# A change to a kernel

A Trainium2 kernel in raw Bass. Each change is traced through the code before it is run; then its result is given, and at the end why.

## The inputs

From the reference program:

~~~python
D_MODEL = 1024
BATCH = 1
SEQ = 512
DEPTH = 1
CHUNK = 64
N_HEADS = D_MODEL // 128
HEAD_DIM = 64
ATT_W = N_HEADS * HEAD_DIM
Q_BLOCK = 128
CONV_C = D_MODEL // 2
CONV_K = 31
PEER_HEADS = 8
PEER_DK = 128
PEER_DHALF = PEER_DK // 2
N_KEYS = 128
N_EXPERTS = N_KEYS * N_KEYS
PEER_TOPK = 16
PEER_BLOCK = 128
ALPHA = (2.0 * DEPTH) ** 0.25
BETA = (8.0 * DEPTH) ** -0.25
LN_EPS = 1e-5
SPLIT_SIZES = (ATT_W, ATT_W, ATT_W, N_HEADS, CONV_C, CONV_C, D_MODEL, D_MODEL)
IN_WIDTH = int(sum(SPLIT_SIZES))
kernel_name = "hybrid_fox_conformer_peer_block"
_drawn_inputs = setup_inputs
def setup_inputs(seed: int = 0) -> dict:
    key = jax.random.key(seed)
    ks = jax.random.split(key, 24)
    f32 = jnp.float32
    nrm = lambda k, shp: jax.random.normal(k, shp, f32)
    L, D = DEPTH, D_MODEL
    return {
        "x": nrm(ks[0], (BATCH, SEQ, D)),
        "c": nrm(ks[1], (BATCH, D)),
        "w_mod": nrm(ks[2], (L, D, 6 * D)) * (0.5 * D ** -0.5),
        "b_mod": nrm(ks[3], (L, 6 * D)) * 0.02,
        "w_in": nrm(ks[4], (L, D, IN_WIDTH)) * D ** -0.5,
        "b_f": jax.random.uniform(ks[5], (L, N_HEADS), f32, 1.0, 5.0),
        "conv_w": nrm(ks[6], (L, CONV_K, CONV_C)) * CONV_K ** -0.5,
        "conv_b": nrm(ks[7], (L, CONV_C)) * 0.02,
        "conv_ln_g": 1.0 + 0.02 * nrm(ks[8], (L, CONV_C)),
        "conv_ln_b": 0.02 * nrm(ks[9], (L, CONV_C)),
        "w_attn_out": nrm(ks[10], (L, ATT_W, D)) * (ATT_W ** -0.5 * BETA),
        "w_conv_out": nrm(ks[11], (L, CONV_C, D)) * (CONV_C ** -0.5 * BETA),
        "w_out": nrm(ks[12], (L, D, D)) * (D ** -0.5 * BETA),
        "ln1_g": 1.0 + 0.02 * nrm(ks[13], (L, D)),
        "ln1_b": 0.02 * nrm(ks[14], (L, D)),
        "peer_wq": nrm(ks[15], (L, D, PEER_HEADS * PEER_DK)) * D ** -0.5,
        "peer_sub_keys": nrm(ks[16], (L, 2, N_KEYS, PEER_DHALF)) * PEER_DHALF ** -0.5,
        "peer_u": nrm(ks[17], (L, N_EXPERTS, D)) * D ** -0.5,
        "peer_v": nrm(ks[18], (L, N_EXPERTS, D)) * BETA,
        "ln2_g": 1.0 + 0.02 * nrm(ks[19], (L, D)),
        "ln2_b": 0.02 * nrm(ks[20], (L, D)),
    }
def setup_inputs(seed=0):
    import zlib
    import numpy as np
    out = dict(_drawn_inputs(seed))
    spreads = {}
    factors = {'conv_b': 3.061, 'conv_ln_g': 3.967, 'conv_ln_b': 4.261, 'ln2_g': 2.835, 'ln2_b': 2.949}
    for name, (base, spread) in spreads.items():
        noise = np.random.default_rng([zlib.crc32(name.encode()), seed]).standard_normal(out[name].shape)
        drawn = base * np.exp(spread * noise) if base else spread * noise
        out[name] = __import__('jax').numpy.asarray(drawn.astype(out[name].dtype))
    for name, factor in factors.items():
        out[name] = (out[name] * factor).astype(out[name].dtype)
    return out
~~~

## The kernel

This version passes the check below. Parts that the changes do not touch are left out, as marked.

~~~python
from contextlib import ExitStack
import concourse.bass as bass
from concourse import mybir
F32 = mybir.dt.float32
F32R = mybir.dt.float32r
I32 = mybir.dt.int32
U32 = mybir.dt.uint32
ALU = mybir.AluOpType
ACT = mybir.ActivationFunctionType
AX = mybir.AxisListType.X
P = 128
D = 1024
T = 512
KD = D // P
TT = T // P
# ... lines 16 to 19 left out
CC = 512
CT = CC // P
TAPS = 31
PH = 8
NK = 128
TOPK = 16
# ... lines 26 to 29 left out
HALF = D // 2
Q0, K0, F0, V0, C0, G0 = 0, 4, 8, 9, 13, 21
Y0, O0, W0, NBLK = 37, 45, 53, 61
RAW = 4
SPL = 3
STREAM = [("mod", 0), ("mod", 8), ("mod", 1), ("mod", 9), ("w", 0), ("mod", 2), ("w", 1), ("mod", 10), ("w", 2)]
# ... lines 36 to 41 left out
AT_STREAM = {e: s for s, e in enumerate(STREAM)}
# ... lines 43 to 46 left out
TD = TT - 1
TN = TD * P
TB = 32
NTB = TN // TB
TOK = 4
WIDE = 8
NBT = P // TOK
NG = CH // GR
# ... lines 55 to 75 stand in the diff
        base = (nc.sbuf_base + 31) // 32 * 32
        def sb(name, shape, dt, kb):
            return nc.alloc_sbuf_tensor_at(name, shape, dt, offset=base + int(kb * KB))
        def sem(name):
            return ctx.enter_context(nc.semaphore(name))
        bank = [ctx.enter_context(nc.psum_tensor(f"bank{i}", [P, 512], F32)) for i in range(8)]
        act_hi = sb("act_hi", [P, KD, T], F32R, 0)
        act_lo = sb("act_lo", [P, KD, T], F32R, 16)
# ... lines 84 to 113 left out
        x2s = sb("x2s", [P, D], F32, 100)
        sc2 = sb("sc2", [P, 2 * PH, NK], F32, 112)
# ... lines 116 to 122 stand in the diff
        wf = sb("wf", [P, 2, TN], F32, 84)
        vhi = sb("vhi", [P, VR, HALF], F32R, 104)
        vlo = sb("vlo", [P, VR, HALF], F32R, 112)
        eh = sb("eh", [P, GR, TN], F32R, 120)
        el = sb("el", [P, GR, TN], F32R, 132)
        vraw = sb("vraw", [P, VR, HALF], F32, 144)
# ... lines 129 to 140 left out
        def small(name, shape, dt):
            n = 4
            for s in shape[1:]:
                n *= s
            t = nc.alloc_sbuf_tensor_at(name, shape, dt, offset=base + cur[0])
            cur[0] += (n + 31) // 32 * 32
            return t
        ident = small("ident", [P, P], F32)
        iota = small("iota", [P, NK], F32)
# ... lines 150 to 152 left out
        convw = small("convw", [P, CT, TAPS], F32)
        convv = small("convv", [P, 3, CT], F32)
        bf = small("bf", [HEADS, 1], F32)
        stats = small("stats", [P, TT, 2, 6], F32)
        mv = small("mv", [P, TT, 2], F32)
        sq = small("sq", [P, 4, TT], F32)
        att_s = small("att_s", [P, 4, TT], F32)
        idxN = small("idxN", [P, SLOTS], I32)
# ... lines 161 to 166 stand in the diff
        sv = sb("sv", [P, PH, 2, TOPK], F32, 105)
        si = sb("si", [P, PH, 2, TOPK], U32, 106)
        sif = sb("sif", [P, PH, 2, TOPK], F32, 107)
        cv = sb("cv", [P, PH, TOPK], F32, 108)
        pos = sb("pos", [P, PH, TOPK], U32, 108.5)
        posf = sb("posf", [P, PH, TOPK], F32, 109)
        sel = sb("sel", [P, 2, PH, TOPK], F32, 109.5)
        gsum = sb("gsum", [P, 2, PH], F32, 110.5)
        selI = sb("selI", [P, 2, P], I32, 111)
# ... lines 176 to 182 stand in the diff
        x_in = [sem(f"x_in{t}") for t in range(TT)]
        c_in = sem("c_in")
# ... lines 185 to 226 left out
        conv_mm = sem("conv_mm")
# ... lines 228 to 246 left out
        sc_mm = sem("sc_mm")
        sc_read = sem("sc_read")
        gate_sub = sem("gate_sub")
        gate_exp = sem("gate_exp")
        sel_r = sem("sel_r")
        eq_r = sem("eq_r")
        eqm_r = sem("eqm_r")
        xs_mm = sem("xs_mm")
        xs_r = sem("xs_r")
# ... lines 256 to 261 stand in the diff
        gel_out = [sem(f"gel_out{i}") for i in range(2)]
        back_in = [sem(f"back_in{i}") for i in range(3)]
        ug_in = [sem(f"ug_in{i}") for i in range(RING)]
# ... lines 265 to 269 left out
        vg_in = [sem(f"vg_in{i}") for i in range(RING)]
# ... lines 271 to 293 left out
            def link(self, ins):
                self.n += 1
                ins.then_inc(self.s, 1)
                self.eng.wait_ge(self.s, self.n)
        def need(eng, s, value):
            if value > 0:
                eng.wait_ge(s, value)
# ... lines 301 to 327 left out
                else:
                    pe.wait_ge(z_act, by_act.index(m) + 1)
# ... lines 330 to 338 stand in the diff
        block = ctx.enter_context(nc.Block())
        @block.sync
        def _(sp):
            sp.dma_start(cs[:], cb.broadcast_to([P, D])).then_inc(c_in, 16)
            for s in range(RAW):
                sp.dma_start(raw[:, s, :], w_modt[STREAM[s][1]]).then_inc(raw_in[s], 16)
                sp.dma_start(xres[:, s, :], x[s * P:(s + 1) * P, :]).then_inc(x_in[s], 16)
            for dst, src in ((bmod[:], b_modc), (bf[:], b_fc), (convw[:], conv_wc), (convv[:], conv_vec)):
                sp.dma_start(dst, src).then_inc(small_in, 16)
            def stream(s):
                kind, n = STREAM[s]
                if s >= RAW:
                    sp.wait_ge(raw_free, s - RAW + 1)
                sp.dma_start(raw[:, s % RAW, :], w_modt[n] if kind == "mod" else wblk[n]).then_inc(raw_in[s % RAW], 16)
            s_f = AT_STREAM[("w", C0 + 2)]
            for s in range(RAW, s_f):
                stream(s)
            sp.wait_ge(f_ready, 1)
# ... lines 357 to 364 stand in the diff
                             keys_t[side]).then_inc(small_in, 16)
            def load_u(c):
                vector, pool_own = low_before(c - RAW + 1)
                need(sp, u_lo, vector)
                need(sp, u_lo_pool, pool_own)
                sp.dma_start(raw[:, c % RAW, :], u_t[c]).then_inc(u_in[c % RAW], 16)
            def load_v(g, k, half):
                n, c = half * GR + k, chunk(GR * g + k)
                need(sp, v_lo, 16 * g + n - VR + 1)
                src = v_half[c, half]
                sp.dma_start(vraw[:, n % VR, :], src).then_inc(v_in[n % VR], 16)
            sp.wait_ge(raw_free, len(STREAM))
            def store_gel(m):
                sp.wait_ge(gel_r, 4 * m + 4)
                sp.dma_start(gel_dram[m], gelz[:, m % 2 * 4:m % 2 * 4 + 4, :]).then_inc(gel_out[m % 2], 16)
# ... lines 380 to 383 left out
            def load_g(q):
                need(sp, w_mul, 4 * q - 4)
                c = chunk(4 * q)
                sp.dma_start(gring[:, q % 2], gates_dram[:, :, c:c + 4, :].rearrange("b p i t -> p b i t")
                             ).then_inc(g_in[q % 2], 16)
            def load_back(pr):
                m = chunk(2 * pr) // 4
                sp.wait_ge(u_mm, CH)
                sp.wait_ge(w_mul, 2 * pr - 4)
                sp.wait_ge(gel_out[m % 2], 16 * (m // 2 + 1))
# ... lines 394 to 400 stand in the diff
                load_v(0, k, 0)
            for c in range(PRE, PRE + RAW):
# ... lines 403 to 422 left out
            for g in range(NG):
                if g == ROW_GROUP:
                    sp.wait_ge(x1_out, 16)
                    sp.dma_start(xfin[:, 0:TD, :], x1_dram[1:TT].rearrange("t p d -> p t d")).then_inc(x1_in, 16)
                    sp.dma_start(xfin[:, TD, :], x1_dram[0]).then_inc(x1_in, 16)
                    for i in range(2):
                        sp.dma_start(rows2[:, 1 + i, :], rows[2 + i:3 + i].broadcast_to([P, D])).then_inc(fin_in, 16)
# ... lines 430 to 434 left out
            for i, t in enumerate((TD, 0, 1)):
                sp.wait_ge(y_p, i + 1)
                r = (t + 1) % TT * P
                sp.dma_start(out[r:r + P, :], xfin[:, t, :]).then_inc(y_out, 16)
            for half in range(2):
                sp.wait_ge(y_r, half + 1)
                cut = slice(half * HALF, (half + 1) * HALF)
                sp.dma_start(out[TD * P:TT * P, cut], xfin[:, TD - 1, cut]).then_inc(y_out, 16)
            sp.wait_ge(y_out, 16 * (TT + 1))
        @block.gpsimd
        def _(pool):
            ch = Chain(pool, pch)
            ch.link(nc.gpsimd.memset(ident[:], 0.0))
            ch.link(nc.gpsimd.affine_select(out=ident[:], in_=ident[:], compare_op=ALU.not_equal, fill=1.0,
# ... lines 449 to 454 stand in the diff
            nc.gpsimd.memset(ka[DH:DH + 2, :, :], 1.0).then_inc(const_r, 1)
            pool.wait_ge(const_r, 1)
            pool.wait_ge(xa_r, 2)
            ch.link(nc.gpsimd.memset(mask[:], 0.0))
            nc.gpsimd.affine_select(out=mask[:], in_=mask[:], compare_op=ALU.is_ge, fill=NEG,
                                    base=T - P, pattern=[[-1, T]], channel_multiplier=1).then_inc(mask_r, 1)
# ... lines 461 to 466 left out
            for k in range(1, TAPS):
                ch.link(nc.gpsimd.tensor_scalar(ptmp[:], hc[:, i, k:k + T], convw[:, i, k:k + 1], None, ALU.mult))
                ch.link(nc.gpsimd.tensor_tensor(conv[:, i, :], conv[:, i, :], ptmp[:], ALU.add))
# ... lines 470 to 472 left out
                pool.dma_start(xres[:, t, :], x[t * P:(t + 1) * P, :]).then_inc(x_again, 16)
            for i in range(2):
# ... lines 475 to 480 stand in the diff
            pool.wait_ge(row_in, 32)
            for i, t in enumerate((3, 2)):
                pool.wait_ge(xa_r, 3 + i)
                gain_bias(xres, outg, rows1, t).then_inc(x1_p, 1)
            pool.wait_ge(x1_p, 2)
            pool.wait_ge(x1_r, 2)
# ... lines 487 to 493 stand in the diff
                    in_offset=bass.IndirectOffsetOnAxis(ap=idxN[:, j:j + 1], axis=0)).then_inc(ug_in[j % RING], 16)
            def low_u(c):
# ... lines 496 to 512 stand in the diff
                    pool.wait_ge(dot_r, SLOTS - RING + n + 1)
                else:
                    pool.wait_ge(quad_mm, (n - RING) // 4 + 1)
                pool.indirect_dma_start(
                    out=ring[:, n % RING, :], out_offset=None, in_=v_tab,
                    in_offset=bass.IndirectOffsetOnAxis(ap=idxT[:, tok:tok + 1], axis=0)).then_inc(vg_in[n % RING], 16)
            pool.wait_ge(fin_in, 32)
            for i, t in enumerate((TD, 0, 1)):
                pool.wait_ge(xa_r, 6 + i + 1)
                nc.gpsimd.tensor_tensor(xfin[:, t, :], acc[:, t, :], rows2[:, 2, :], ALU.add).then_inc(y_p, 1)
        @block.scalar
        def _(act):
# ... lines 525 to 656 left out
            for n in range(W0, NBLK):
# ... lines 658 to 661 left out
                if n == W0:
                    act.wait_ge(xs_mm, 1)
                    for half in range(2):
                        nc.scalar.activation(x2s[:, half * HALF:(half + 1) * HALF], bank[2 + half][:, :],
                                             ACT.Copy).then_inc(xs_r, 1)
# ... lines 667 to 670 left out
            def gelu(c):
                m = c // 4
                act.wait_ge(u_mm, c + 1)
                if c >= PRE:
                    act.wait_ge(w_mul, c - PRE + 1)
# ... lines 676 to 678 left out
            def ahead(c):
                if c:
# ... lines 681 to 690 stand in the diff
                nc.scalar.activation(stage[:, s, :, t0:t0 + TOK].rearrange("p i t -> p t i"),
                                     bank[2 + b % 2][:, :].rearrange("p (t i) -> p t i", t=TOK),
# ... lines 693 to 721 stand in the diff
            def part_v(g, n, last=False):
                act.wait_ge(v_in[n % VR], 16 * (4 * g + n // VR + 1))
                before = v_before(n, last)
                if before is not None:
                    need(act, v_mm, 16 * g + before + 1)
                hi_slot, _ = v_slot(n, last)
                nc.scalar.activation(hi_slot, vraw[:, n % VR, :], ACT.Copy).then_inc(v_hi, 1)
            for j in range(FILL):
# ... lines 730 to 736 stand in the diff
                    part_v(0, j - 5)
            gelu(PRE - 1)
            def group(g, last=False):
                for k in range(GR):
                    if k == 0:
                        part_w(GR * g + GR - 1, GR - 1)
                    c = PRE + GR * g + k
# ... lines 744 to 752 left out
                if g == W_GROUP:
                    act.wait_ge(dot_r, SLOTS)
# ... lines 755 to 774 left out
        def _(dve):
# ... lines 776 to 781 left out
            def entry():
                s = done[0]
                kind, n = STREAM[s]
# ... lines 785 to 797 left out
            def scales(last, roots, between=lambda: None, shift=True, ts=slice(0, TT), meanwhile=None):
# ... lines 799 to 803 left out
                nc.vector.tensor_scalar(sq[:, 0, ts], mv[:, ts, 1], EPS, None, ALU.add).then_inc(var_r, 1)
# ... lines 805 to 846 left out
            for kd in range(KD + 1):
                if kd < KD:
# ... lines 849 to 851 left out
                    both = modc[:, kd:kd + 9:8]
                    nc.vector.tensor_tensor(both, both, bmod[:, kd:kd + 9:8], ALU.add).then_inc(mod_r, 1)
# ... lines 854 to 856 left out
            for n in range(G0):
                if n > 1:
                    until(n + 2)
                if n == F0:
                    dve.wait_ge(blk_mm, n + 1)
                    nc.vector.tensor_scalar(frow[:, 2, :], bank[z_bank[n]][0:HEADS, :], bf[:, 0:1], None,
                                            ALU.add).then_inc(f_log, 1)
# ... lines 864 to 949 left out
            dve.wait_ge(conv_mm, 1)
# ... lines 951 to 954 left out
            dve.wait_ge(conv_mm, 2)
            nc.vector.tensor_scalar(rbc[:, 0, :], bank[5][:, :], EPS, None, ALU.add).then_inc(conv_v, 1)
# ... lines 957 to 974 left out
            for j in range(4):
# ... lines 976 to 978 left out
                for r in range(2):
                    nc.vector.tensor_tensor(ga[:, 2 * j + r, :], ga[:, 2 * j + r, :], gb[:, 2 * j + r, :],
                                            ALU.add).then_inc(m_raw, 1)
                for r in range(2):
                    m = 2 * j + r
                    dve.wait_ge(a_hi, KD + m + 1)
# ... lines 985 to 997 left out
            def gate_bank(t, half):
# ... lines 999 to 1001 left out
                else:
                    dve.wait_ge(blk_mm, O0 + 4 * half + 4)
# ... lines 1004 to 1053 left out
            def low_u(c):
                if on_pool(c):
                    return
                dve.wait_ge(u_hi, c + 1)
                nc.vector.tensor_tensor(wlo[:, c % SPL, :], raw[:, c % RAW, :],
                                        whi[:, c % SPL, :].bitcast(F32), ALU.subtract).then_inc(u_lo, 1)
            def dot(j):
                dve.wait_ge(ug_in[j % RING], 16 * (j // RING + 1))
                nc.vector.scalar_tensor_tensor(out=ring[:, j % RING, :], in0=ring[:, j % RING, :], scalar=1.0,
                                               in1=x2s[:], op0=ALU.mult, op1=ALU.mult,
                                               accum_out=own_a[:, j:j + 1]).then_inc(dot_r, 1)
            dots = iter(range(SLOTS))
            def best(lists, top, idx, spare, between, free=None):
# ... lines 1067 to 1105 stand in the diff
                        shape = [P, PH, na, nb]
                        last = nc.vector.tensor_tensor(
                            dst[:, :, off:off + na * nb].rearrange("p h (a b) -> p h a b", b=nb),
                            src[:, :, 0, a:a + na].unsqueeze(3).broadcast_to(shape),
# ... lines 1110 to 1121 stand in the diff
                                        ALU.subtract).then_inc(gate_sub, 1)
                def compare(h):
                    shape = [P, TOPK, NCAND]
                    nc.vector.tensor_tensor(eq[:, h % 2], posf[:, h, :].unsqueeze(2).broadcast_to(shape),
# ... lines 1126 to 1132 stand in the diff
                compare(0)
# ... lines 1134 to 1160 stand in the diff
                link(nc.vector.tensor_copy(selI[:, 0, :], bank[2][:, 0:P]))
                link(nc.vector.tensor_scalar(selI[:, 1, :], selI[:, 0, :], NK - 1, None, ALU.bitwise_and))
                link(nc.vector.tensor_scalar(selI[:, 0, :], selI[:, 0, :], NK.bit_length() - 1, None,
# ... lines 1164 to 1174 stand in the diff
                                             ALU.is_equal))
                nc.vector.tensor_tensor(row[:, 0], selT[:, 1, part].unsqueeze(2).broadcast_to(shape), keys_of,
# ... lines 1177 to 1205 stand in the diff
                if g < BESIDE:
                    dve.wait_ge(gel_r, c + 1)
                    src = gelz[:, c % PS, :]
                else:
                    dve.wait_ge(back_in[pr % 3], 16 * ((pr - BESIDE * GR // 2) // 3 + 1))
                    src = gback[:, pr % 3, c % 2, :]
# ... lines 1212 to 1226 left out
            def wait_sum(g, half, t):
                if t < TD - 1 or (g == NG - 1 and half == 1):
                    dve.wait_ge(pv_mm, 2 * (TD - 1) * g + (TD - 1) * half + t + 1)
                else:
                    dve.wait_ge(v_mm, 16 * g + GR * half + GR)
            def add(g, half, first):
                for t in range(TD):
# ... lines 1234 to 1236 left out
                    src = pv_bank(g, half, t)[:, :]
                    if first:
                        nc.vector.tensor_copy(dst, src).then_inc(pv_add, 1)
                    else:
                        nc.vector.tensor_tensor(dst, dst, src, ALU.add).then_inc(pv_add, 1)
            def residual(t, half):
                cut = slice(half * HALF, (half + 1) * HALF)
                dve.wait_ge(pv_add, 2 * TD * (NG - 2))
# ... lines 1245 to 1252 left out
            def gated_sum(g, t, half):
                cut = slice(half * HALF, (half + 1) * HALF)
                dve.wait_ge(pv_add, 2 * TD * g + TD * half + t + 1)
# ... lines 1256 to 1271 left out
            def group(g, first=False, last=False):
# ... lines 1273 to 1310 left out
                for k in range(GR):
# ... lines 1312 to 1319 left out
                    if g == W_GROUP and k == 1:
                        dve.wait_ge(own_gel, 1)
                        nc.vector.tensor_tensor(own_a[:], own_a[:], own_g[:], ALU.mult).then_inc(own_w, 1)
# ... lines 1323 to 1330 left out
                    if g == W_GROUP and k > 5:
                        for i in (2 * k - 12, 2 * k - 11):
                            part = slice(i * QUAD, (i + 1) * QUAD)
                            nc.vector.tensor_tensor(wz[:, part, :],
                                                    wT[:, part].unsqueeze(2).broadcast_to([P, QUAD, QUAD]),
                                                    eye[:], ALU.mult).then_inc(wz_r, 1)
                if last:
                    for t in range(TD):
# ... lines 1339 to 1349 stand in the diff
                if j >= 5:
                    low_v(0, j - 5)
# ... lines 1352 to 1360 left out
            for half in range(2):
                finished(xfin, acc, rows2, TD - 1, slice(half * HALF, (half + 1) * HALF)).then_inc(y_r, 1)
        @block.tensor
        def _(pe):
# ... lines 1365 to 1384 left out
            def low_ready(n):
                pe.wait_ge(raw_free, AT_STREAM[("w", n)] + 1)
# ... lines 1387 to 1488 left out
            last.then_inc(conv_mm, 1)
# ... lines 1490 to 1494 left out
            last.then_inc(conv_mm, 1)
# ... lines 1496 to 1508 left out
            for half in range(2):
                for b in range(4):
                    if half == 0:
                        pe.wait_ge(a_lo, KD + 2 * b + 2)
# ... lines 1513 to 1523 left out
            pe.wait_ge(u_raw, 2 * KD)
# ... lines 1525 to 1532 left out
            def first_product(c, kds=range(KD)):
                if kds[0] == 0:
                    if on_pool(c):
                        pe.wait_ge(u_lo_pool, low_before(c + 1)[1])
                    else:
                        pe.wait_ge(u_lo, low_before(c + 1)[0])
                    need(pe, gel_r, c - 1)
                for kd in kds:
                    w = slice(kd * P, (kd + 1) * P)
                    last = three(bank[c % 2][:, 0:TN], whi[:, c % SPL, w], wlo[:, c % SPL, w],
# ... lines 1543 to 1600 stand in the diff
                pe.wait_ge(w_lo, GR * g + k + 1)
                for t in range(TD):
                    if k == 0:
                        need(pe, pv_add, 2 * TD * (g - 1) + TD * half + t + 1)
# ... lines 1605 to 1610 left out
            def quad(i):
                if i == 0:
                    pe.wait_ge(wz_r, 4)
                    pe.wait_ge(pv_add, 2 * TD * V_GROUP)
                for j in range(4):
                    n = 4 * i + j
                    pe.wait_ge(vg_in[n % RING], 16 * (n // RING + 1))
# ... lines 1618 to 1623 left out
            def beside(g, half, k):
                r = g - V_GROUP
                four = 0 <= r < 2
                first = 4 * r if r < 2 else 8 + 3 * (r - 2)
                if 0 <= r and (k in (3, 7) if half == 0 or four else k == 4):
                    i = first + 2 * half + (k == 7)
                    if i < QUAD:
                        quad(i)
            def group(g, last=False):
                for k in range(GR):
# ... lines 1634 to 1636 left out
                    if g == ROW_GROUP and k == 2:
                        pe.wait_ge(pv_add, 2 * TD * g)
# ... lines 1639 to 1642 left out
                if not last:
                    for k in range(GR):
                        second_product(g, k, 1)
                        if g == W_GROUP and k == 3:
                            pe.wait_ge(own_w, 1)
                            pe.wait_ge(gel_r, CH)
                            nc.tensor.transpose(bank[0][:, 0:P], own_a[:], ident[:]).then_inc(wT_mm, 1)
# ... lines 1650 to 1653 left out
            for t in range(TD):
                c = slice(t * P, (t + 1) * P)
                pe.wait_ge(pv_add, 2 * TD * (g - 1) + TD + t + 1)
# ... lines 1657 to 1662 left out
def kernel(**inputs):
# ... lines 1664 to 1675 left out
    gates = cbc + CC
# ... lines 1677 to 1708 left out
~~~

## The check

Each version is built for the chip and then run in the instruction-level simulator with its race detector on. The run must end, and the outputs must be finite and agree with the reference within bounds. A version can fail by a data race, a semaphore race, a deadlock, NaN or inf, wrong values, a read of memory that it has not written, or a refusal by the build. The simulator fills memory that was never written with NaN and refuses most reads of bytes that still belong to an earlier tile.

## Change 1, to the kernel above

~~~diff
--- before.py
+++ after.py
@@ -55,21 +55,33 @@
 SLOTS = PH * TOPK
 RING = 8
 QUAD = 32
-PRE_S, PRE_L, FILL = 14, 8, 8
-SPILL = TT * PRE_S + TD * PRE_L
+ORDER = (1, 2, 3, 0)
+STEPS = (16, 16, 24, 24)
+S_AT = (0, 16, 32, 56)
+FILL = 8
+SPILL = sum(STEPS)
 BESIDE = (CH - SPILL) // GR
 PRE = SPILL + FILL
 PS = 8
 VR = 4
-DOT_L = 0
-DOT_F = (1, 1, 1, 1, 1, 1, 1, 1)
+DOT_F = (0, 1, 1, 1, 1, 1, 1, 2)
 DOT_G = (3, 3, 3, 3, 3, 3, 3, 3)
-SEARCHING = (0, 1, 2, 3, 4, 5, 7)
+SEARCHING = ((0, 1, 2, 3, 4, 5, 7), (0, 1, 2, 3, 4, 5, 7), (4, 5, 7, 8), (4, 5, 7, 8))
+LOWS = ((1, 1, 1, 1, 1, 1, 1, 1, 1, 1, 1, 1, 1, 1, 1, 1, 0), (1, 2, 1, 3, 1, 2, 1, 1, 1, 2, 1, 2, 1, 2, 1, 2, 0))
+ONES = (0, 2, 0, 2, 0, 1, 1, 1, 1, 1, 1, 1, 1, 1, 1, 1, 1)
+LAID = TD - 1
+BUFS = 4
+SEL_UNIT, GATE_LEAD = 12, 4
+GATE_UNIT = [KD * GATE_LEAD + b * KD * (STEPS[2] - GATE_LEAD) // NBT for b in range(NBT)]
+EXP_STEP = (10, 10, 16, 16)
+SCATTERS = ((1,) * 6 + (13,), (1, 1, 1, 45), (1, 1, 1, 1))
+ZERO_AT = 2
 W_GROUP = BESIDE - 2
 V_GROUP = W_GROUP + 1
 ROW_GROUP = NG - 4
 assert len(DOT_F) == FILL and len(DOT_G) == GR
-assert TD * DOT_L * PRE_L + sum(DOT_F) + sum(DOT_G) * V_GROUP == SLOTS
+assert sum(DOT_F) + sum(DOT_G) * V_GROUP == SLOTS
+assert [sum(n) for n in LOWS] == [STEPS[0], STEPS[2]] and sum(ONES) * WIDE == P
 def build(nc, x, cb, b_modc, w_modt, wblk, b_fc, conv_wc, conv_vec, keys_t, u_t, u_tab, v_tab, rows, out):
     with ExitStack() as ctx:
         KB = 1024
@@ -116,7 +128,10 @@
         stage = sb("stage", [P, 2, NK, TB], F32, 120)
         eq = sb("eq", [P, 2, TOPK, NCAND], F32, 192)
         selT = sb("selT", [P, 3, P], F32, 199)
-        one = [sb(f"one{i}", [P, 2, WIDE, NK], F32, kb) for i, kb in enumerate((184, 112))]
+        one = [sb(f"one{i}", [P, 2, WIDE, NK], F32, 152 + 8 * i) for i in range(BUFS)]
+        selS = sb("selS", [P, SLOTS], I32, 190)
+        selW = sb("selW", [P, SLOTS], F32, 190.5)
+        zeros = sb("zeros", [P, HALF], F32, 132)
         ring = sb("ring", [P, RING, D], F32, 152)
         acc = sb("acc", [P, TT, D], F32, 184)
         gring = sb("gring", [P, 2, NTB, 4, TB], F32, 72)
@@ -161,6 +176,8 @@
         idxT = small("idxT", [P, P], I32)
         own_g = small("own_g", [P, SLOTS], F32)
         own_a = small("own_a", [P, SLOTS], F32)
+        tokI = small("tokI", [P, 2], I32)
+        tokF = small("tokF", [P, 3], F32)
         assert cur[0] <= nc.sbuf_usable_end - base, cur[0]
         mask = sb("mask", [P, T], F32, 85.5)
         keys = sb("keys", [P, 2 * NK], F32, 104)
@@ -176,7 +193,8 @@
         cand = sb("cand", [P, PH, NCAND], F32, 184)
         cand2 = sb("cand2", [P, PH, NCAND], F32, 186)
         ecand = sb("ecand", [P, PH, NCAND], F32, 188)
-        gates_dram = nc.dram_tensor("gates_by_key", [NTB, P, NK, TB], F32, kind="Internal").ap()
+        gates_flat = nc.dram_tensor("gates_by_key", [NTB * P * NK * TB, 1], F32, kind="Internal").ap()
+        gates_dram = gates_flat.rearrange("(b p i t) o -> b p i (t o)", p=P, i=NK, t=TB)
         gel_dram = nc.dram_tensor("gelu_ahead", [SPILL // 4, P, 4, TN], F32, kind="Internal").ap()
         x1_dram = nc.dram_tensor("x_after_first", [TT, P, D], F32, kind="Internal").ap()
         small_in = sem("small_in")
@@ -256,6 +274,9 @@
         selT_mm = sem("selT_mm")
         selT_sb = sem("selT_sb")
         one_r = sem("one_r")
+        zero_r = sem("zero_r")
+        zero_out = sem("zero_out")
+        gate_add = sem("gate_add")
         gt_mm = sem("gt_mm")
         gt_sb = sem("gt_sb")
         stage_out = [sem(f"stage_out{i}") for i in range(2)]
@@ -330,9 +351,8 @@
         def tri(q):
             return P * q * (q + 1) // 2
         v_half = v_tab.rearrange("(c e) (h d) -> c h e d", e=P, h=2)
-        S_AT = (0, PRE_S, 2 * PRE_S, 3 * PRE_S + PRE_L)
         def on_pool(c):
-            return any(c - c0 - 2 in SEARCHING for c0 in S_AT)
+            return any(c - c0 - 2 in steps for c0, steps in zip(S_AT, SEARCHING))
         def low_before(c):
             theirs = sum(on_pool(i) for i in range(c))
             return c - theirs, theirs
@@ -357,8 +377,16 @@
             for h in range(HEADS):
                 sp.dma_start(qa[DH:DH + 1, h, :], frow[h:h + 1, 0, :]).then_inc(aug_in, 16)
                 sp.dma_start(ka[DH + 1:DH + 2, h, :], frow[h:h + 1, 1, :]).then_inc(aug_in, 16)
+            first_zero = AT_STREAM[("w", O0 + ZERO_AT)]
             for s in range(s_f, len(STREAM)):
                 stream(s)
+                z = s - first_zero
+                if z == 0:
+                    sp.wait_ge(zero_r, 1)
+                if 0 <= z < 2 * (P // TB):
+                    part = gates_dram[z // 2, :, z % 2 * (NK // 2):(z % 2 + 1) * (NK // 2), :]
+                    sp.dma_start(part.rearrange("p (a i) t -> p a (i t)", a=4),
+                                 zeros[:].unsqueeze(1).broadcast_to([P, 4, HALF])).then_inc(zero_out, 16)
             sp.wait_ge(const_r, 2)
             for side in range(2):
                 sp.dma_start(keys[side * DH:(side + 1) * DH, side * NK:(side + 1) * NK],
@@ -394,7 +422,8 @@
                 sp.dma_start(gback[:, pr % 3], gel_dram[m, :, 2 * (pr % 2):2 * (pr % 2) + 2, :]
                              ).then_inc(back_in[pr % 3], 16)
             for i in range(2):
-                sp.wait_ge(stage_out[i], 16 * (NTB // 2))
+                sp.wait_ge(stage_out[i], 16 * (LAID * NBT // 16))
+            sp.wait_ge(gate_add, 16 * SLOTS)
             for i in range(2):
                 load_g(i)
             for k in range(VR):
@@ -449,6 +478,7 @@
                                             base=0, pattern=[[-1, P]], channel_multiplier=1))
             nc.gpsimd.iota(iota[:], pattern=[[1, NK]], base=0, channel_multiplier=0,
                            allow_small_or_imprecise_dtypes=True)
+            nc.gpsimd.iota(tokI[:], pattern=[[0, 2]], base=0, channel_multiplier=1)
             nc.gpsimd.memset(consts[:], 1.0 / CC)
             ch.link(nc.gpsimd.memset(hc[:, :, 0:TAPS - 1], 0.0))
             ch.link(nc.gpsimd.memset(qa[DH:DH + 2, :, :], 1.0))
@@ -475,6 +505,8 @@
                 pool.dma_start(rows1[:, 1 + i, :], rows[i:i + 1].broadcast_to([P, D])).then_inc(row_in, 16)
             pool.wait_ge(blk_mm, O0)
             nc.gpsimd.memset(keys[:], 0.0).then_inc(const_r, 1)
+            pool.wait_ge(conv_mm, 2)
+            nc.gpsimd.memset(zeros[:], 0.0).then_inc(zero_r, 1)
             def gain_bias(dst, src, rows_of, t):
                 ch.link(nc.gpsimd.tensor_tensor(src[:, t, :], src[:, t, :], rows_of[:, 1, :], ALU.mult))
                 return nc.gpsimd.tensor_tensor(dst[:, t, :], src[:, t, :], rows_of[:, 2, :], ALU.add)
@@ -487,7 +519,8 @@
             pool.dma_start(x1_dram.rearrange("t p d -> p t d"), xres[:]).then_inc(x1_out, 16)
             def gather(j):
                 if j == 0:
-                    pool.wait_ge(sel_r, 1)
+                    pool.wait_ge(sel_r, TT)
+                    pool.wait_ge(gt_mm, NBT * LAID)
                 need(pool, dot_r, j - RING + 1)
                 pool.indirect_dma_start(
                     out=ring[:, j % RING, :], out_offset=None, in_=u_tab,
@@ -496,17 +529,29 @@
                 pool.wait_ge(u_hi, c + 1)
                 nc.gpsimd.tensor_tensor(wlo[:, c % SPL, :], raw[:, c % RAW, :], whi[:, c % SPL, :].bitcast(F32),
                                         ALU.subtract).then_inc(u_lo_pool, 1)
-            issued = 0
-            for t in range(TT):
-                for i in SEARCHING:
-                    low_u(S_AT[t] + i + 2)
-                if t > 1 and DOT_L:
-                    for j in range(issued, DOT_L * PRE_L * (t - 1) + RING):
-                        gather(j)
-                    issued = DOT_L * PRE_L * (t - 1) + RING
-            for j in range(issued, SLOTS):
+            def scatter(n):
+                if n == 0:
+                    pool.wait_ge(sel_r, 1)
+                    pool.wait_ge(zero_out, 16 * 2 * (P // TB))
+                if n % TOPK == 0:
+                    need(pool, gate_add, 16 * n)
+                pool.indirect_dma_start(
+                    out=gates_flat, out_offset=bass.IndirectOffsetOnAxis(ap=selS[:, n:n + 1], axis=0),
+                    in_=selW[:, n:n + 1], in_offset=None, compute_op=ALU.add).then_inc(gate_add, 16)
+            for i in SEARCHING[0]:
+                low_u(S_AT[0] + i + 2)
+            scattered = 0
+            for s in range(1, TT):
+                for i, count in zip(SEARCHING[s], SCATTERS[s - 1]):
+                    low_u(S_AT[s] + i + 2)
+                    for n in range(scattered, scattered + count):
+                        scatter(n)
+                    scattered += count
+            for n in range(scattered, SLOTS):
+                scatter(n)
+            for j in range(SLOTS):
                 gather(j)
-            pool.wait_ge(selT_sb, 1)
+            pool.wait_ge(selT_sb, TT - 1)
             for n in range(P):
                 tok = n % 4 * QUAD + n // 4
                 if n < RING:
@@ -681,10 +726,12 @@
                     gelu(c - 1)
                 if c + 2 < CH:
                     part_u(c + 2)
-            def gates(t, b):
-                n = NBT * (t - 1) + b
+            def gates(l, b):
+                n = NBT * l + b
                 blk, t0 = n // (TB // TOK), b % (TB // TOK) * TOK
                 s = blk % 2
+                if n == 0:
+                    act.wait_ge(zero_out, 16 * 2 * (P // TB))
                 if t0 == 0 and blk > 1:
                     act.wait_ge(stage_out[s], 16 * (blk // 2))
                 act.wait_ge(gt_mm, n + 1)
@@ -693,29 +740,21 @@
                                      ACT.Copy).then_inc(gt_sb, 1)
                 if t0 == TB - TOK:
                     act.wait_ge(gt_sb, n + 1)
-                    act.dma_start(gates_dram[blk], stage[:, s]).then_inc(stage_out[s], 16)
-            def selecting(t, c0):
-                for j in range(PRE_S):
-                    ahead(c0 + j)
-                    if j == 9:
-                        act.wait_ge(gate_sub, t + 1)
+                    act.dma_start(gates_dram[P // TB + blk], stage[:, s]).then_inc(stage_out[s], 16)
+            def selecting(s):
+                for j in range(STEPS[s]):
+                    ahead(S_AT[s] + j)
+                    if j == EXP_STEP[s]:
+                        act.wait_ge(gate_sub, s + 1)
                         nc.scalar.activation(sel[:, 1, :, :], cv[:], ACT.Exp).then_inc(gate_exp, 1)
-            def laying(t, c0):
-                for b in range(NBT):
-                    if b % 4 == 0:
-                        ahead(c0 + b // 4)
-                    gates(t, b)
+                    if s >= TT - LAID:
+                        for b in range(NBT):
+                            if GATE_UNIT[b] // KD == j:
+                                gates(s - TT + LAID, b)
             part_u(0)
             part_u(1)
-            selecting(0, 0)
-            c0 = PRE_S
-            for t in range(1, TT):
-                selecting(t, c0)
-                c0 += PRE_S
-                if t > 1:
-                    laying(t - 1, c0)
-                    c0 += PRE_L
-            laying(TT - 1, c0)
+            for s in range(TT):
+                selecting(s)
             def part_w(c, k):
                 act.wait_ge(w_mul, c + 1)
                 nc.scalar.activation(eh[:, k, :], wf[:, k % 2, :], ACT.Copy).then_inc(w_hi, 1)
@@ -730,7 +769,7 @@
                 ahead(SPILL + j)
                 if j == 4:
                     for i in range(2):
-                        act.wait_ge(stage_out[i], 16 * (NTB // 2))
+                        act.wait_ge(stage_out[i], 16 * (LAID * NBT // 16))
                 if j >= 4:
                     part_w(j - 4, j - 4)
                 if j >= 5:
@@ -1067,39 +1106,53 @@
                 for o, v in zip(top, lists):
                     last = nc.vector.max(o[:, 0:8], v)
                 link(last)
-                between()
+                between(1)
                 for o, v, i in zip(top, lists, idx):
                     nc.vector.max_index(i[:, 0:8], o[:, 0:8], v)
-                between()
+                between(2)
                 for o, v, w in zip(top, lists, spare):
                     last = nc.vector.match_replace(w, o[:, 0:8], v, NEG)
                 link(last)
                 if free is not None:
                     nc.vector.nop().then_inc(free, 1)
-                between()
+                between(3)
                 for o, w in zip(top, spare):
                     last = nc.vector.max(o[:, 8:16], w)
                 link(last)
-                between()
+                between(4)
                 for o, w, i in zip(top, spare, idx):
                     last = nc.vector.max_index(i[:, 8:16], o[:, 8:16], w)
                 link(last)
-                between()
+                between(5)
             both = [(h, s) for h in range(PH) for s in range(2)]
             heads = range(PH)
-            def select(t, c0):
-                split = [0]
-                def ahead():
-                    if split[0] < PRE_S:
-                        low_u(c0 + split[0] + 2)
-                        split[0] += 1
-                ahead()
-                dve.wait_ge(sc_mm, t + 1)
-                best([bank[4 + h // 2][:, (h % 2) * 256 + s * NK:(h % 2) * 256 + (s + 1) * NK] for h, s in both],
-                     [sv[:, h, s, :] for h, s in both], [si[:, h, s, :] for h, s in both],
-                     [sc2[:, 2 * h + s, :] for h, s in both], ahead, sc_read)
+            def select(s):
+                t = ORDER[s]
+                lays = s - TT + LAID
+                made = [0, 0]
+                def beside(point):
+                    if lays >= 0 and point == 1:
+                        transposed(s - 1)
+                    lows, ones = LOWS[lays >= 0][point], ONES[point] if lays >= 0 else 0
+                    for i in range(max(lows, ones)):
+                        if i < lows:
+                            low_u(S_AT[s] + made[0] + 2)
+                            made[0] += 1
+                        if i < ones:
+                            one_hots(lays, made[1])
+                            made[1] += 1
+                beside(0)
+                dve.wait_ge(sc_mm, s + 1)
+                best([bank[4 + h // 2][:, (h % 2) * 256 + e * NK:(h % 2) * 256 + (e + 1) * NK] for h, e in both],
+                     [sv[:, h, e, :] for h, e in both], [si[:, h, e, :] for h, e in both],
+                     [sc2[:, 2 * h + e, :] for h, e in both], beside, sc_read)
                 link(nc.vector.tensor_copy(sif[:], si[:]))
-                link(nc.vector.tensor_scalar(sif[:, :, 0, :], sif[:, :, 0, :], float(NK), None, ALU.mult))
+                if s == 0:
+                    nc.vector.tensor_scalar(sif[:, :, 0, :], sif[:, :, 0, :], float(TB), None, ALU.mult)
+                    link(nc.vector.tensor_scalar(sif[:, :, 1, :], sif[:, :, 1, :], float(NK * TB), tokF[:, 2:3],
+                                                 ALU.mult, ALU.add))
+                else:
+                    link(nc.vector.tensor_scalar(sif[:, :, 0, :], sif[:, :, 0, :], float(NK), None, ALU.mult))
                 for src, dst in ((sv, cand), (sif, ecand)):
                     off = 0
                     for a, na, nb in RECTS:
@@ -1110,12 +1163,10 @@
                             src[:, :, 1, 0:nb].unsqueeze(2).broadcast_to(shape), ALU.add)
                         off += na * nb
                 link(last)
-                while split[0] < 7:
-                    ahead()
+                beside(6)
                 best([cand[:, h, :] for h in heads], [cv[:, h, :] for h in heads],
-                     [pos[:, h, :] for h in heads], [cand2[:, h, :] for h in heads], lambda: None)
-                while split[0] < 8:
-                    ahead()
+                     [pos[:, h, :] for h in heads], [cand2[:, h, :] for h in heads], lambda point: None)
+                beside(7)
                 nc.vector.tensor_copy(posf[:], pos[:])
                 link(nc.vector.tensor_copy(gsum[:, 1, :], cv[:, :, 0]))
                 nc.vector.tensor_tensor(cv[:], cv[:], gsum[:, 1, :].unsqueeze(2).broadcast_to([P, PH, TOPK]),
@@ -1126,7 +1177,7 @@
                                             iota[:, 0:NCAND].unsqueeze(1).broadcast_to(shape),
                                             ALU.is_equal).then_inc(eq_r, 1)
                 def numbered(h):
-                    dve.wait_ge(eq_r, 8 * t + (h + 1))
+                    dve.wait_ge(eq_r, 8 * s + (h + 1))
                     nc.vector.tensor_tensor(eq[:, h % 2], eq[:, h % 2],
                                             ecand[:, h, :].unsqueeze(1).broadcast_to([P, TOPK, NCAND]),
                                             ALU.mult).then_inc(eqm_r, 1)
@@ -1134,27 +1185,29 @@
                 compare(1)
                 numbered(0)
                 for h in heads:
-                    ahead()
+                    beside(8 + h)
                     if h + 1 < PH:
                         numbered(h + 1)
-                    dve.wait_ge(eqm_r, 8 * t + (h + 1))
+                    dve.wait_ge(eqm_r, 8 * s + (h + 1))
                     link(nc.vector.tensor_reduce(sel[:, 0, h, :], eq[:, h % 2], AX, ALU.add))
                     if h + 2 < PH:
                         compare(h + 2)
-                dve.wait_ge(gate_exp, t + 1)
+                beside(16)
+                dve.wait_ge(gate_exp, s + 1)
                 link(nc.vector.tensor_reduce(gsum[:, 0, :], sel[:, 1, :, :], AX, ALU.add))
                 link(nc.vector.reciprocal(gsum[:, 1, :], gsum[:, 0, :]))
-                to = sel[:, 1, :, :] if t else own_g[:].rearrange("p (h k) -> p h k", k=TOPK)
+                weights = {0: selW, TT - 1: own_g}
+                numbers = {0: selS, TT - 1: idxN}
+                to = weights[s][:].rearrange("p (h k) -> p h k", k=TOPK) if s in weights else sel[:, 1, :, :]
                 last = nc.vector.tensor_tensor(to, sel[:, 1, :, :],
                                                gsum[:, 1, :].unsqueeze(2).broadcast_to([P, PH, TOPK]), ALU.mult)
-                if t == 0:
-                    last = nc.vector.tensor_copy(idxN[:].rearrange("p (h k) -> p h k", k=TOPK), sel[:, 0, :, :])
+                if s in numbers:
+                    link(last)
+                    last = nc.vector.tensor_copy(numbers[s][:].rearrange("p (h k) -> p h k", k=TOPK), sel[:, 0, :, :])
                 last.then_inc(sel_r, 1)
-                while split[0] < PRE_S:
-                    ahead()
-            def transposed(t):
-                dve.wait_ge(selT_mm, t + 1)
-                if t == 0:
+            def transposed(s):
+                dve.wait_ge(selT_mm, s)
+                if ORDER[s] == 0:
                     nc.vector.tensor_copy(idxT[:], bank[2][:, 0:P]).then_inc(selT_sb, 1)
                     return
                 nc.vector.tensor_copy(selT[:, 2, :], bank[2][:, P:2 * P])
@@ -1164,11 +1217,13 @@
                                              ALU.logical_shift_right))
                 link(nc.vector.tensor_copy(selT[:, 0:2, :], selI[:]))
                 nc.vector.nop().then_inc(selT_sb, 1)
-            def one_hots(t, o):
+            def one_hots(l, o):
                 shape = [P, WIDE, NK]
-                n = P // WIDE * (t - 1) + o
-                need(dve, gt_mm, 2 * n - 2)
-                row = one[o % 2]
+                n = P // WIDE * l + o
+                if n == 0:
+                    dve.wait_ge(xs_r, 2)
+                need(dve, gt_mm, 2 * (n - BUFS) + 2)
+                row = one[n % BUFS]
                 part = slice(o * WIDE, (o + 1) * WIDE)
                 keys_of = iota[:].unsqueeze(1).broadcast_to(shape)
                 link(nc.vector.tensor_tensor(row[:, 1], selT[:, 0, part].unsqueeze(2).broadcast_to(shape), keys_of,
@@ -1177,29 +1232,15 @@
                                         ALU.is_equal)
                 nc.vector.tensor_tensor(row[:, 1], row[:, 1], selT[:, 2, part].unsqueeze(2).broadcast_to(shape),
                                         ALU.mult).then_inc(one_r, 1)
-            def laying(t, c0):
-                one_hots(t, 0)
-                for o in range(P // WIDE):
-                    if o + 1 < P // WIDE:
-                        one_hots(t, o + 1)
-                    if o % 2 == 1:
-                        low_u(c0 + o // 2 + 2)
-                        for _ in range(DOT_L):
-                            dot(next(dots))
+            nc.vector.tensor_scalar(tokI[:, 1:2], tokI[:, 1:2], TB.bit_length() - 1, None, ALU.logical_shift_right)
+            link(nc.vector.tensor_scalar(tokI[:, 0:1], tokI[:, 0:1], TB - 1, None, ALU.bitwise_and))
+            link(nc.vector.tensor_copy(tokF[:, 0:2], tokI[:]))
+            link(nc.vector.tensor_scalar(tokF[:, 2:3], tokF[:, 1:2], float(P * NK * TB), tokF[:, 0:1],
+                                         ALU.mult, ALU.add))
             low_u(0)
             low_u(1)
-            select(0, 0)
-            transposed(0)
-            dve.wait_ge(xs_r, 2)
-            c0 = PRE_S
-            for t in range(1, TT):
-                select(t, c0)
-                c0 += PRE_S
-                if t > 1:
-                    laying(t - 1, c0)
-                    c0 += PRE_L
-                transposed(t)
-            laying(TT - 1, c0)
+            for s in range(TT):
+                select(s)
             def weigh(g, k):
                 n = GR * g + k
                 c, q, pr = chunk(n), n // 4, n // 2
@@ -1339,11 +1380,14 @@
                         last_sum(t, 0)
             for j in range(FILL):
                 low_u(SPILL + j + 2)
+                if j == 1:
+                    transposed(TT - 1)
                 for _ in range(DOT_F[j]):
                     dot(next(dots))
                 if j == 4:
                     for i in range(2):
-                        dve.wait_ge(stage_out[i], 16 * (NTB // 2))
+                        dve.wait_ge(stage_out[i], 16 * (LAID * NBT // 16))
+                    dve.wait_ge(gate_add, 16 * SLOTS)
                 if j >= 4:
                     weigh(0, j - 4)
                     low_w(0, j - 4)
@@ -1543,58 +1587,55 @@
                                  act_hi[:, kd, P:T], act_lo[:, kd, P:T], kd == 0, kd == KD - 1)
                 if kds[-1] == KD - 1:
                     last.then_inc(u_mm, 1)
-            def retrieval_scores(t):
-                need(pe, sc_read, t)
+            def retrieval_scores(s):
+                t = ORDER[s]
+                need(pe, sc_read, s)
                 for h in range(PH):
                     last = mm(bank[4 + h // 2][:, (h % 2) * 256:(h % 2 + 1) * 256], qT[:, h, t * P:(t + 1) * P],
                               keys[:], start=True, stop=True)
                 last.then_inc(sc_mm, 1)
-            def sel_T(t):
-                pe.wait_ge(sel_r, t + 1)
+            def sel_T(s):
+                pe.wait_ge(sel_r, s + 1)
                 pe.wait_ge(xs_r, 2)
-                need(pe, selT_sb, t)
-                need(pe, gt_sb, NBT * (t - 1))
-                for r in range(2):
-                    if t or r == 0:
-                        last = nc.tensor.transpose(bank[2][:, r * P:(r + 1) * P],
-                                                   sel[:, r, :, :].rearrange("p h k -> p (h k)"), ident[:])
+                need(pe, selT_sb, s - 1)
+                need(pe, gt_sb, NBT * (s - TT + LAID))
+                for r in range(2 if ORDER[s] else 1):
+                    src = sel[:, r, :, :].rearrange("p h k -> p (h k)")
+                    last = nc.tensor.transpose(bank[2][:, r * P:(r + 1) * P], src, ident[:])
                 last.then_inc(selT_mm, 1)
-            def token_gates(t, b):
-                n = NBT * (t - 1) + b
+            def token_gates(l, b):
+                n = NBT * l + b
                 pe.wait_ge(one_r, n // 2 + 1)
                 need(pe, gt_sb, n - 1)
                 if b == 0:
-                    pe.wait_ge(selT_sb, t + 1)
-                row = one[n // 2 % 2]
+                    pe.wait_ge(selT_sb, l + 1)
+                row = one[n // 2 % BUFS]
                 for j in range(TOK):
                     i = n % 2 * TOK + j
                     last = mm(bank[2 + b % 2][:, j * NK:(j + 1) * NK], row[:, 0, i, :], row[:, 1, i, :],
                               start=True, stop=True)
                 last.then_inc(gt_mm, 1)
-            def selecting(t, c0):
-                for j in range(PRE_S):
-                    first_product(c0 + j)
-                    if j == PRE_S // 2 and t + 1 < TT:
-                        retrieval_scores(t + 1)
-            def laying(t, c0):
-                for b in range(NBT):
-                    token_gates(t, b)
-                    first_product(c0 + b // 4, range(b % 4 * 2, b % 4 * 2 + 2))
+            def selecting(s):
+                lays = s - TT + LAID
+                for unit in range(STEPS[s] * KD):
+                    if lays >= 0:
+                        if unit == SEL_UNIT:
+                            sel_T(s - 1)
+                        for b in range(NBT):
+                            if GATE_UNIT[b] == unit:
+                                token_gates(lays, b)
+                    if s + 1 < TT and unit == STEPS[s] * KD // 2:
+                        retrieval_scores(s + 1)
+                    first_product(S_AT[s] + unit // KD, (unit % KD,))
             retrieval_scores(0)
-            selecting(0, 0)
-            sel_T(0)
-            c0 = PRE_S
-            for t in range(1, TT):
-                selecting(t, c0)
-                c0 += PRE_S
-                if t > 1:
-                    laying(t - 1, c0)
-                    c0 += PRE_L
-                sel_T(t)
-            laying(TT - 1, c0)
-            for c in range(SPILL, PRE):
-                first_product(c)
-            pe.wait_ge(gt_sb, NBT * TD)
+            for s in range(TT):
+                selecting(s)
+            for unit in range(FILL * KD):
+                if unit == SEL_UNIT:
+                    sel_T(TT - 1)
+                first_product(SPILL + unit // KD, (unit % KD,))
+            pe.wait_ge(selT_sb, TT - 1)
+            pe.wait_ge(gt_sb, NBT * LAID)
             def second_product(g, k, half):
                 n = half * GR + k
                 pe.wait_ge(v_lo, 16 * g + n + 1)
~~~

### Trace

1. Hunks in order.
   - Constants: STEPS (16,16,24,24), ORDER, S_AT, LOWS, ONES, GATE_UNIT, SCATTERS, LAID=2, BUFS=4.
   - SBUF: `one` becomes four 8 KiB buffers at 152 to 184; `selS`, `selW` at 190; `zeros` at 132; small `tokI`, `tokF`.
   - DRAM: `gates_flat` is viewed as `gates_dram`. Semaphores: `zero_r`, `zero_out`, `gate_add`.
   - `on_pool` gets per-step sets.
   - SP: eight zero stores, new `stage_out` totals, a `gate_add` wait.
   - Pool: token iota, `zeros` memset, `scatter`, gathers held on `sel_r` and `gt_mm`.
   - ACT: `gates` now run inside `selecting`.
   - DVE: `beside(point)` interleaves `low_u` and `one_hots`; token offsets; `transposed(s-1)`.
   - PE: `sel_T` and `token_gates` are placed by unit.

2. Counts. SPILL = 80 and S_AT = 0, 16, 32, 56 agree. `sum(DOT_F)` = 8 and 24 × V_GROUP was already the rest of SLOTS. LOWS[0] sums to 16 and LOWS[1] to 24; ONES sums to 16, times 8 = 128. The asserts hold.

3. Scatter index. TB=32, so side 0 is scaled by 32, side 1 by 4096, and the token term is (tok>>5)·524288 + (tok&31). `gates_dram[b,p,i,t]` has strides 524288, 4096, 32, 1. In the laid path `row[:, 0]`, from the low part (side 1), gives the output partition, and the high part gives i. The two paths agree. The maximum is below 4·524288 = 2097152, exact in fp32.

4. Do two accumulates meet on one element? Each scatter has one token per partition, so its indices are unique. Within a head the 16 experts differ; between heads they may repeat. `if n % TOPK == 0: need(pool, gate_add, 16 * n)` waits for all earlier heads in full. The Trainium skill's DMA page asks exactly this wait for accumulating DMAs on the same bytes. Zeroing is covered by `zero_out` 16·8, eight DMAs. Closed.

5. `zeros` at 132 to 134 lies in `stage` (120 to 152). ACT waits for `zero_out` before its first `gates`. `ring` at 152 overlaps `one`; the first gather waits for `gt_mm` 64, after which no product reads `one`. Closed by those two lines.

6. Does `sel_T(2)` overwrite bank 2 early? `need(pe, gt_sb, NBT * (s - TT + LAID))` gives 0 for s=2, although gates 0 to 31 ran just before. At unit 12 of step 3, PE has already begun `first_product(57)`, which needs `gel_r` 56, hence `gelu(55)`. ACT issues that in `ahead(56)`, after its `act.wait_ge(gt_sb, n + 1)` at n=31. For `sel_T(3)`, `first_product(81)` needs `gelu(79)`, likewise behind the wait for 64. Ordered, though by a roundabout path.

7. Laying, step s=2, S=32. GATE_UNIT[b] = 32 + b·8·20//32 = 32 + 5b. ACT runs `gates(0, b)` at j = GATE_UNIT[b]//8, after `ahead(S + j)`, which does `gelu(S+j-1)` and `part_u(S+j+2)`. Gate b needs `gt_mm` b+1, whose product needs `one_r` b//2+1, so one_hots b//2 must be issued by DVE. On DVE, low number m is `low_u(S + m + 2)`, which waits `u_hi` S+m+3 unless that low is left to Pool. Its `part_u` is issued in `ahead(S + m)`, so after every gate with 32+5b < 8m. The question is whether DVE has always issued one_hots for those gates before low m.

8. First trips, counting from the tuples. Points 0 to 4 issue lows m = 0 to 7 and one_hots 0 to 3. Low m=7 needs gates below unit 56, b ≤ 4, one_hots 2. Point 5: m=8 needs b ≤ 6, one_hots 3; then one_hots 4; then m=9 needs b ≤ 7, one_hots 3. These pass.

9. Middle trips; within a point the loop takes the low first, then the one-hot of the same i. The table gives the largest gate before low m and its one_hots, against the last one already issued.
   - Point 6: m=10, b 9, needs 4, has 4.
   - Point 7: m=11, b 11, needs 5, has 5.
   - Point 8: m=12, b 12, needs 6, has 6.
   - Point 9: m=13, b 14, needs 7, has 7; m=14, b 15, needs 7, has 8.
   - Point 10: m=15, b 17, needs 8, has 8.
   - Point 11: m=16, b 19, needs 9, has 9; m=17, b 20, needs 10, has 10.
   - Point 12: m=18, gates below unit 144: 32+5·22 = 142, so b 22, needs 11, has 10.

10. Test point 12 again. LOWS[1][0..11] = 1+2+1+3+1+2+1+1+1+2+1+2 = 18, so the next low is m=18. ONES[0..11] = 2+2+7 = 11, so one_hots 0 to 10 are issued and number 11 is next. LOWS[1][12] = 1 and ONES[12] = 1, and `if i < lows` stands first. Is this low left to Pool? c = 52; c−c0−2 = 18 for c0=32, and (4,5,7,8) lacks it. The other steps give 50, 34 and −6, none in a set. So DVE does `dve.wait_ge(u_hi, 53)` before one_hots 11.

11. The other side. `part_u(52)` is issued only in `ahead(50)`, at j=18. At j=17 ACT runs gates 21 (unit 137) and 22 (unit 142). Gate 22 waits `gt_mm` 23; PE's `token_gates(0, 22)` waits `one_r` 12, which one_hots 11 raises. DVE waits for ACT, ACT for PE, PE for DVE. Queue timing cannot open this: each wait blocks its own in-order stream. The body of `part_u` is left out, but the printed `low_u(c)` counts c+1 in `u_hi`, matching one increment per part. A load already prefetched into `raw` does not help, since the wait is on `u_hi`.

12. Places after it. `GATE_UNIT` is the same for step 3. In `FILL`, `sel_T(TT - 1)` at unit 12 needs `sel_r` 4, and DVE's `transposed(TT - 1)` comes after two lows; no further cycle appears.

13. Weighing. Scatter addressing, zeroing, buffer overlap and bank 2 all close. The cycle at point 12 of step 2 is certain on every schedule and lies before any output is stored. The run is expected to stop with DVE, ACT and PE waiting on one another; the residual doubt is the unprinted `part_u`.

Verdict before the run: it deadlocks (chance of passing: 6 in 100).

### Result

The version deadlocked.

~~~text
DeadlockException: Deadlock detected!
simulate(): machine quiescent with 20 timeline(s) still parked — deadlock:
  core 0 I-13533: parked on SemWait { wait: SyncWait { sync_type: semaphore, id: 182, ant_name: Some("one_r"), wait_mode: sem_ge_imm, wait_value: Some(12), wait_reg: None }, receive_overhead_ns: 12 }
  core 0 I-1980: parked on SemWait { wait: SyncWait { sync_type: semaphore, id: 221, ant_name: Some("u_hi"), wait_mode: sem_ge_imm, wait_value: Some(63), wait_reg: None }, receive_overhead_ns: 35 }
  core 0 I-4090: parked on SemWait { wait: SyncWait { sync_type: semaphore, id: 186, ant_name: Some("gt_mm"), wait_mode: sem_ge_imm, wait_value: Some(23), wait_reg: None }, receive_overhead_ns: 8 }
  core 0 I-584: parked on SemWait { wait: SyncWait { sync_type: semaphore, id: 225, ant_name: Some("gel_r"), wait_mode: sem_ge_imm, wait_value: Some(52), wait_reg: None }, receive_overhead_ns: 0 }
  core 0 I-7458: parked on SemWait { wait: SyncWait { sync_type: semaphore, id: 221, ant_name: Some("u_hi"), wait_mode: sem_ge_imm, wait_value: Some(53), wait_reg: None }, receive_overhead_ns: 7 }
[cut]
~~~

## Trying a fix

Steps 10 and 11 found it: DVE is parked on `u_hi` 53, ACT on `gt_mm` 23, PE on `one_r` 12. `ONES` must supply one_hots 11 before low 18; lows 21, 22 and 23 likewise need 13, 14 and 15. Moving entries earlier keeps the sum.

~~~diff
--- before.py
+++ after.py
@@ -69,5 +69,5 @@
 SEARCHING = ((0, 1, 2, 3, 4, 5, 7), (0, 1, 2, 3, 4, 5, 7), (4, 5, 7, 8), (4, 5, 7, 8))
 LOWS = ((1, 1, 1, 1, 1, 1, 1, 1, 1, 1, 1, 1, 1, 1, 1, 1, 0), (1, 2, 1, 3, 1, 2, 1, 1, 1, 2, 1, 2, 1, 2, 1, 2, 0))
-ONES = (0, 2, 0, 2, 0, 1, 1, 1, 1, 1, 1, 1, 1, 1, 1, 1, 1)
+ONES = (0, 2, 0, 2, 0, 1, 1, 1, 1, 1, 1, 2, 1, 2, 1, 0, 0)
 LAID = TD - 1
 BUFS = 4
~~~

Point 11 now issues one_hots 10 and 11, point 13 issues 13 and 14, point 14 issues 15, so every later low finds its one-hots. The sum stays 16. Earlier one-hots could starve on the four buffers, but number 15 needs `gt_mm` 24, at unit 147, whose products need lows only through 16; low 21 precedes it. The left-out lines and faults behind the deadlock, in the scatters or buffer overlaps, remain the risk. Chance of passing: 77 in 100.

The patched version passed the check.

The pass confirms that the run ends and its outputs agree, with no race reported; the patched version was not run on a chip. The patch cures the cycle without an added wait, and gives up only the even spread of the late one-hots. "`ONES` must supply" is too strong: other places to mend are `LOWS`, by delaying lows, or the two tests in `beside`, swapped, together with an earlier number 15.

## Why change 1 failed

The rule: an item that blocks an in-order stream may stand only behind every item which that stream must itself supply before the wait can be met. It comes from the code, since each stream stops at its own wait. Before the change `laying` kept it: it issued `one_hots(t, o + 1)` before `low_u(c0 + o // 2 + 2)`. The Trainium skill's page on hangs names an unsatisfiable set of waits as a cause, so a chip would hang too.

The trace in hindsight. Steps 9 to 11 decided it, and step 9's table recounts correctly. One step proves false: step 12 says that "no further cycle appears". With the failing tables, low 21 (point 14) needs one_hots 13 and has only 0 to 12, low 22 (point 15) needs number 14 and has only 0 to 13, and low 23 needs number 15, which comes at point 16. Step 3 uses the same tables and repeats all of these. The patched version moves the one-hots for these lows too; no run tested them apart.

Steps 7 and 11 rested on the left-out body of `part_u`, taken as one `u_hi` increment per part; the run stopped where that reading puts it. Scatters, zeroing and bank 2 were closed by reading. The failing run could not test their outputs, but the patched version keeps those lines unchanged and passes. The trace named no second fault.

To carry over. When a change interleaves two kinds of work on one engine from count tables, and one kind waits on engines that in turn wait for the other kind, list for each blocking item the producer items that must already be issued, and check every point, including the order within a point.
